# A change to a kernel

A Trainium2 kernel in raw Bass. Each change is traced through the code before it is run; then its result is given, and at the end why.

## The inputs

From the reference program:

~~~python
D_MODEL = 1024
BATCH = 1
SEQ = 256
DEPTH = 2
D_MIX = D_MODEL
HEAD_DIM = 64
RET_HEADS = 4
RET_WIDTH = RET_HEADS * HEAD_DIM
RET_CHUNK = 128
ROPE_BASE = 10000.0
NSA_HEADS = 8
NSA_KV_HEADS = 2
NSA_GROUP = NSA_HEADS // NSA_KV_HEADS
NSA_WIDTH = NSA_HEADS * HEAD_DIM
NSA_KV_WIDTH = NSA_KV_HEADS * HEAD_DIM
CMP_LEN = 32
CMP_STRIDE = 16
SEL_LEN = 64
N_SELECT = 16
WINDOW = 512
NSA_QBLOCK = 64
N_BRANCH = 3
FORCE_SCORE = 1.0e4
LRU_WIDTH = D_MIX - RET_WIDTH - NSA_WIDTH
LRU_BLOCKS = 4
LRU_BLOCK_DIM = LRU_WIDTH // LRU_BLOCKS
CONV_WIDTH = 4
LRU_C = 8.0
DEEPNORM_ALPHA = (2.0 * DEPTH) ** 0.25
DEEPNORM_BETA = (8.0 * DEPTH) ** -0.25
LN_EPS = 1e-5
IN_SIZES = (RET_WIDTH,) * 4 + (NSA_WIDTH,) + (NSA_KV_WIDTH,) * 6 + (NSA_WIDTH, NSA_HEADS * N_BRANCH, LRU_WIDTH, LRU_WIDTH)
D_IN = sum(IN_SIZES)
IN_SPLIT_POINTS = tuple(int(v) for v in np.cumsum(IN_SIZES)[:-1])
N_MIXERS = 2
DSW_GROUPS = ((128, 1), (512, 4), (2048, 16))
DSW_N_GROUPS = len(DSW_GROUPS)
def setup_inputs(seed=0):
    out = dict(first_inputs(seed))
    for name, value in second_inputs(seed + 1).items():
        if name != "x":
            out[name + "_2"] = value
    return out
def setup_inputs(seed=0):
    import zlib
    import numpy as np
    out = dict(_drawn_inputs(seed))
    spreads = {}
    factors = {'nsa_cmp_pos': 4.6,
     'lru_conv_b': 4.727,
     'lru_b_a': 8.0,
     'lru_b_x': 8.0,
     'norm_mix_2': 6.167,
     'norm_ffn_2': 3.516,
     'a_q_gain_2': 8.0,
     'a_k_gain_2': 8.0,
     'b_q_gain_2': 8.0,
     'b_k_gain_2': 8.0}
    for name, (base, spread) in spreads.items():
        noise = np.random.default_rng([zlib.crc32(name.encode()), seed]).standard_normal(out[name].shape)
        drawn = base * np.exp(spread * noise) if base else spread * noise
        out[name] = __import__('jax').numpy.asarray(drawn.astype(out[name].dtype))
    for name, factor in factors.items():
        out[name] = (out[name] * factor).astype(out[name].dtype)
    return out
~~~

## The kernel

This version passes the check below. Parts that the changes do not touch are left out, as marked.

~~~python
import math
from contextlib import ExitStack
import numpy as np
import concourse.bass as bass
from concourse import mybir
S = 256
TT = S // 128
D = 1024
KD = D // 128
HD = 64
LAYERS = 2
D_IN = 3352
# ... lines 13 to 15 left out
ALPHA = (2.0 * LAYERS) ** 0.25
# ... lines 17 to 55 left out
def build(nc, dram, out):
    F = mybir.dt.float32
    FR = mybir.dt.float32r
# ... lines 59 to 62 left out
    BLOCKS = []
    FIRST = {}
    def add_blocks(name, w, row0, rows, col_list, form, use):
        FIRST.setdefault(name, len(BLOCKS))
        for c0, n in col_list:
            BLOCKS.append(dict(w=w, row0=row0, kts=rows // 128, c0=c0, n=n, form=form, use=use,
                               first=True, last=True, act0=0, name=name))
    IN_COLS = [(COL["nq"], 512), (COL["nkc"], 512), (COL["nkw"], 512), (2560, COL["lx"] - 2560)]
    for l in range(LAYERS):
# ... lines 72 to 76 left out
    def add_ffn(l):
        add_blocks(f"up{l}", dram["ffn_w1_2"][l], 0, D, [(512 * i, 512) for i in range(8)], "feat", "relu2")
        FIRST[f"down{l}"] = len(BLOCKS)
        for c in range(2):
            for k in range(4):
                BLOCKS.append(dict(w=dram["ffn_w2_2"][l], row0=k * D, kts=8, c0=512 * c, n=512, form="tok",
# ... lines 83 to 91 left out
    NB = len(BLOCKS)
    CHUNKS = [(b, j) for b in range(NB) for j in range(BLOCKS[b]["kts"] // 4)]
    CHUNK0 = [sum(x["kts"] // 4 for x in BLOCKS[:b]) for b in range(NB + 1)]
    RAW = 3
    RING = 4
    PAIRED = [FIRST["out0"], FIRST["in1"], FIRST["out1"], FIRST["dsw"]]
# ... lines 98 to 103 left out
    def freed(b, half):
        before = sum(d["last"] for d in BLOCKS[:b])
        return before - bank(b, half) + half + 1 if paired(b) else before + 1
    def used(c):
        return sum(j < BLOCKS[b]["kts"] // 4 - 1 for b, j in CHUNKS[:c + 1])
# ... lines 109 to 111 left out
    ACT0 = [sum(ACTS[:i]) // 2 for i in range(11)]
    TRANS0 = [sum(n // 2 - c for n, c in zip(ACTS[:i], LRU_CHUNK)) for i in range(10)]
# ... lines 114 to 122 left out
    EMPTIED = {c: (empties(*c), 1 + sum(empties(*o) == empties(*c) for o in ORDER[:i])) for i, c in enumerate(ORDER)}
# ... lines 124 to 126 left out
    with ctx:
        def sb(name, shape, dt=F):
            return ctx.enter_context(nc.sbuf_tensor(name, shape, dt))
        def sem(name):
            return ctx.enter_context(nc.semaphore(name))
# ... lines 132 to 135 left out
        w_raw = sb("w_raw", [128, RAW, 4, 512])
        w_hi = sb("w_hi", [128, RING, 4, 512], FR)
        w_lo = sb("w_lo", [128, RING, 4, 512], FR)
# ... lines 139 to 150 left out
        conv_w = sb("conv_w", [128, LAYERS, 2, 4])
        lru_v = sb("lru_v", [128, LAYERS, 4, 2])
        lru_hb = sb("lru_hb", [128, LAYERS, 2, 2])
        lru_sp = sb("lru_sp", [128, LAYERS * 2])
        lam_exp = sb("lam_exp", [128, LAYERS * 2])
        lam_p = sb("lam_p", [128, 4, LAYERS * 2])
# ... lines 157 to 159 left out
        gate_w = sb("gate_w", [128, LAYERS, 2, 2, 128])
# ... lines 161 to 169 left out
        with nc.sbuf_tensor("area", [128, AREA], F) as area:
# ... lines 171 to 210 left out
        ln_f = cut(12288, 16, "p (v k) -> p v k", v=2)
        ln_fs = cut(12304, 16, "p (v k) -> p v k", v=2)
        qkv = cut(0, 9216, "p (t n) -> p t n", t=TT)
        sq = [cut(at, 1024, "p (t n) -> p t n", t=TT) for at in (9216, 13312)]
        stage = cut(10240, 3072, "p (s c n) -> p s c n", s=2, c=6)
        big_P = cut(13312, 2304, "p (s n) -> p s n", s=2)
        big_PT = cut(15616, 1536, "p (s n) -> p s n", s=4)
        bias_T = cut(17152, 1536, "p (s n) -> p s n", s=2)
        hot = cut(TT * 2840 + 4608, 1536, "p (k n) -> p k n", k=4)
        vec = cut(TT * 2840 + 6144, 1536, "p (k n) -> p k n", k=4)
        ps = [ctx.enter_context(nc.psum_tensor(f"ps{i}", [128, 512], F)) for i in (0, 1)]
        ps23 = ctx.enter_context(nc.psum_tensor("ps23", [128, 1024], F))
        ps4, ps5, ps6, ps7 = [ctx.enter_context(nc.psum_tensor(f"ps{i}", [128, 512], F)) for i in (4, 5, 6, 7)]
        tr_bank = [ps4, ps5]
        nsa_bank = [ps4, ps5, ps23[:, 0:512], ps23[:, 512:1024], ps6, ps7]
        act_bank = [ps4, ps5, ps23[:, 0:512], ps23[:, 512:1024]]
        bias_vec = nc.dram_tensor("bias_vec", [4, 16, 384], F, kind="Internal").ap()
# ... lines 228 to 233 stand in the diff
        consts_in = sem("consts_in")
        ident_in = sem("ident_in")
        x_in = [sem("x_in0"), sem("x_in1")]
        hot_in = sem("hot_in")
        gatew_zero = sem("gatew_zero")
        relb_in = sem("relb_in")
        relb_one = sem("relb_one")
        cw_in = sem("cw_in")
        ln_in = sem("ln_in")
        y_ready = sem("y_ready")
        ln_norm = sem("ln_norm")
        ln_fs_done = sem("ln_fs_done")
        scaled_done = sem("scaled_done")
        at_ps = sem("at_ps")
        at_hi = sem("at_hi")
        at_lo = sem("at_lo")
        vec_ps = sem("vec_ps")
# ... lines 251 to 303 left out
        dve_step = sem("dve_step")
# ... lines 305 to 309 left out
                 "up0": FFN0_U, "moba": MOBA_U, "mobao": MOBA_Y, "up1": FFN1_U}
        def y_bank(i):
            return (ps23[:, 0:512], ps23[:, 512:1024], ps4, ps5)[i]
        def bank_of(a, i):
            return y_bank(i) if a in (Y0, Y1, DSW_Y, MOBA_Y) else act_bank[i]
        def t_bank(ph, u, g):
            return (ps4, ps5, ps[0])[g] if ph == 2 else ps4 if ph < 2 else tr_bank[u % 2]
        def stage_plan(ph, p):
            first = p < 2
            b23 = (ps4, ps5) if first else (ps[0], ps[1])
            if ph == 3:
                return [(b23[c], [0], c) for c in range(2)]
            return [(tr_bank[c], [0, 1], c) for c in range(2)] + [(b23[c], [2], c) for c in range(2)]
        USED_BY = ["in0", "out0", "in1", "out1", "dsw", "dswo", "up0", "moba", "mobao", "up1"]
        last_block = {}
        for b, d in enumerate(BLOCKS):
            last_block[d["name"]] = b
        def blocks(name):
# ... lines 328 to 333 stand in the diff
        def tiles(b, half):
            return Y_ORDER if BLOCKS[b]["use"] == "deepnorm" and half == 0 else list(range(BLOCKS[b]["kts"]))
        def split_after(b, half):
            c = CHUNK0[b + 1] - 1 if half else CHUNK0[b]
            return [c + RING] if c + RING < len(CHUNKS) and (half or BLOCKS[b]["kts"] == 8) else []
        HIDDEN0 = {0: 0, 1: 16}
        AHEAD_A = [2, 1] + [2] * 12 + [0, 2]
        AHEAD_B = [3, 0] + [2] * 12 + [0, 2]
        block = ctx.enter_context(nc.Block())
        @block.sync
        def _(sp):
# ... lines 345 to 351 stand in the diff
            rows = out[0].rearrange("(t p) d -> p t d", p=128)
            for half in range(2):
                sp.wait_ge(acc_free[half], free_count(NB) - 1)
            sp.dma_start(rows[:, :, 0:512], x[:, :, 0:512]).then_inc(out_done, 16)
            for half in range(2):
                sp.wait_ge(acc_free[half], free_count(NB))
                sp.dma_start(rows[:, half, 512:1024], x[:, half, 512:1024]).then_inc(out_done, 16)
# ... lines 359 to 364 stand in the diff
                    pool.wait_ge(lru_y, l)
                    pool.wait_ge(ret_done, l)
                for v in range(2):
                    pool.dma_start(cw[:, v], dram["nsa_cmp_w"][l, v].rearrange("(m q) e -> q m e", q=128)).then_inc(cw_in, 16)
                for v in range(2):
                    for e in range(2):
                        pool.dma_start(cmp_pos[64 * e:64 * e + 64, v, :],
                                       dram["nsa_cmp_pos"][l, v].rearrange("(m e) d -> e d m", e=2)[e]).then_inc(cw_in, 16)
                if l == 0:
                    pool.wait_ge(vec_sb, 1)
                    pool.dma_start(bias_vec[0:3, 0:8].rearrange("k h m -> h k m"), vec[0:8, 0:3, :]).then_inc(vec_out, 16)
                    pool.dma_start(bias_vec[3, 0:16], vec[0:16, 3, :]).then_inc(vec_out, 16)
                b = FIRST[f"in{l}"] + 1
                for half in range(2):
                    pool.wait_ge(acc_free[half], free_count(b) + 1)
                pool.wait_ge(relb_one, 1)
                for v in range(2):
                    c0 = COL[("nkc", "nvc")[v]]
# ... lines 383 to 386 left out
                if l == 0:
                    for m in range(LAYERS):
# ... lines 389 to 392 left out
                    for m in range(LAYERS):
# ... lines 394 to 402 left out
            pool.wait_ge(w_hi_done, 2)
            with nc.allow_non_contiguous_dma(reason="vectors of one element per partition"):
                pool.dma_start(hot[0:33], dram["c_hot"]).then_inc(hot_in, 16)
                pool.dma_start(relb[0:32, :], dram["rel_bias_2"]).then_inc(relb_in, 16)
                for dst, src in ((rope, "c_rope"), (decay, "c_decay"),
                                 (causal, "c_causal"), (cmp_mask, "c_cmp_mask"), (cmp_any, "c_cmp_any"),
                                 (head_of, "c_head_of"), (half_of, "c_half_of"), (rep, "c_rep")):
                    n = len(dst.shape)
                    pool.dma_start(dst[tuple([slice(None)] * n)], dram[src]).then_inc(consts_in, 16)
                compression_operands(0)
                for i, nm in enumerate(("a_q_gain_2", "a_k_gain_2", "b_q_gain_2", "b_k_gain_2")):
                    for e in range(2):
                        pool.dma_start(qk_g[64 * e:64 * e + 64, i:i + 1], dram[nm][0].rearrange("(p o) -> p o", o=1)).then_inc(small_in, 16)
                for l in range(LAYERS):
                    pool.dma_start(norm_g[:, l], dram["norm_mix_2"][l].rearrange("(c p) -> p c", p=128)).then_inc(small_in, 16)
                    pool.dma_start(norm_g[:, 2 + l], dram["norm_ffn_2"][l].rearrange("(c p) -> p c", p=128)).then_inc(small_in, 16)
                for l in range(LAYERS):
                    if l:
                        compression_operands(l)
                    pool.wait_ge(y_ready, 2 * l + 2)
                    pool.wait_ge(lru_y, l + 1)
# ... lines 424 to 429 stand in the diff
                        pool.wait_ge(x_new, TT * LAYERS)
                        pool.wait_ge(vec_out, 32)
                    elif u == DSW_HEADS or u == DSW_HEADS + 1:
                        for half in range(2):
                            pool.wait_ge(acc_free[half], free_count(FIRST["moba"]))
                    else:
                        pool.wait_ge(ttr_done, g - 2 + 1)
                    if u < DSW_HEADS:
                        src = bass.AP(bias_vec.tensor, u * 384, [[1, 128], [16 * 384, 3], [1, S]])
                        dst = bias_T[:, u % 2, :].rearrange("p (g n) -> p g n", g=3)
                    else:
                        src = bass.AP(bias_vec.tensor, (3 * 16 + u - DSW_HEADS) * 384, [[1, 128], [1, S]])
                        dst = bias_T[:, u % 2, 0:S]
                    pool.dma_start(dst, src).then_inc(bias_in[u % 2], 16)
        SMALL = 16 * (8 + LAYERS * 2)
        @block.tensor
        def _(pe):
            def operand(b, half, k):
                name = BLOCKS[b]["name"]
                if name.startswith("down") and half == 0:
                    pe.wait_ge(hl_done, HIDDEN0[int(name[-1])] + (BLOCKS[b]["act0"] + k) // 2 + 1)
                elif name in ("in1", "dsw") and b == FIRST[name]:
                    pe.wait_ge(at_lo, ACT0[NEEDS[name]] + 2 * half + k // 4 + 1)
                elif name in ("out0", "out1") and b == FIRST[name] and half == 0:
                    pe.wait_ge(at_lo, ACT0[NEEDS[name]] + Y_ORDER.index(k) // 2 + 1)
                elif b == FIRST[name] and half == 0:
                    a = NEEDS[name]
                    pe.wait_ge(at_lo, min(ACT0[a] + LRU_CHUNK[a] + k // 2 + 1, ACT0[a + 1]))
            def token_steps(b, half, ks):
                d = BLOCKS[b]
                n = d["n"]
                hidden = d["name"].startswith("down")
                o = ps[bank(b, half)][:, 0:n]
                order = tiles(b, half)
                for k in ks:
                    c = CHUNK0[b] + k // 4
                    first, last = d["first"] and k == order[0], d["last"] and k == order[-1]
# ... lines 467 to 473 stand in the diff
                        ah = h_hi[:, d["act0"] + k, 128 * half:128 * half + 128]
                        al = h_lo[:, d["act0"] + k, 128 * half:128 * half + 128]
                    else:
                        ah = act_hi[:, k, 128 * half:128 * half + 128]
                        al = act_lo[:, k, 128 * half:128 * half + 128]
                    wh, wl = w_hi[:, c % RING, k % 4, 0:n], w_lo[:, c % RING, k % 4, 0:n]
                    pe.matmul(o, ah, wh, start=first, stop=False)
                    pe.matmul(o, ah, wl, start=False, stop=False)
                    mm = pe.matmul(o, al, wh, start=False, stop=last)
                    if k == order[-1]:
                        mm.then_inc(acc_ready, 1)
                    elif half == 1 and k % 4 == 3:
                        mm.then_inc(w_used, 1)
                    yield
            def tokens(b, half, ks):
                for _ in token_steps(b, half, ks):
                    pass
# ... lines 491 to 497 stand in the diff
                    o = ps[f // 2][:, (f % 2) * S:(f % 2) * S + S]
                    cols = slice(128 * f, 128 * f + 128)
                    for k in range(4 * j, 4 * j + 4):
                        if f == 0 and k % 2 == 0:
                            operand(b, 0, k)
                        wh, wl = w_hi[:, c % RING, k % 4, cols], w_lo[:, c % RING, k % 4, cols]
                        early = k < 4 and d["use"] == "relu2"
                        ah = early_acts[:, 0, k, :] if early else act_hi[:, k, :]
                        al = early_acts[:, 1, k, :] if early else act_lo[:, k, :]
                        pe.matmul(o, wh, ah, start=k == 0 and f % 2 == 0, stop=False)
                        pe.matmul(o, wh, al, start=False, stop=False)
                        mm = pe.matmul(o, wl, ah, start=False, stop=k == 7 and f % 2 == 1)
                        if k == 4 * j + 3:
                            if j == 1 and f % 2 == 1:
                                mm.then_inc(acc_ready, 1)
                            elif j == 0 and f == 3:
                                mm.then_inc(w_used, 1)
# ... lines 515 to 520 left out
            def chunk_steps(b, j):
                if BLOCKS[b]["form"] == "feat":
# ... lines 523 to 526 left out
            def part(b, j, halfway=None):
                if BLOCKS[b]["form"] == "feat":
                    features(b, j, halfway)
                    return
                ks = range(4 * j, 4 * j + 4) if BLOCKS[b]["kts"] == 8 else range(2 * j, 2 * j + 2)
# ... lines 532 to 563 left out
            def residual_acts(name, part):
                for t in range(TT):
                    pe.wait_ge(acc_free[t], free_count(last_block[name]) + part)
# ... lines 567 to 621 left out
            def retention_output(l):
                pe.wait_ge(rs_sb, RET_HEADS * l + RET_HEADS)
                for half in range(2):
                    pe.wait_ge(acc_free[half], free_count(FIRST[f"out{l}"]))
# ... lines 626 to 725 left out
            def attention(ph, units):
                pairs = units // 2
                for half in range(2):
                    pe.wait_ge(acc_free[half], free_count(FIRST[("dswo", "mobao")[ph - 2]]))
                for u in range(units):
# ... lines 731 to 733 left out
                    if u + 2 < units:
# ... lines 735 to 741 left out
                    if u == units - 2 and ph != 2:
                        transpose_acts(Y_OF[ph], y, 0, (0,))
                    if u == units - 1:
                        transpose_acts(Y_OF[ph], y, 0, (1,) if ph != 2 else (0,))
                    unit(ph, u, "output")
            def nsa_transposes(l, chunks, before):
                for half in range(2):
                    pe.wait_ge(acc_free[half], free_count(FIRST[f"in{l}"] + before))
# ... lines 750 to 795 left out
            def lru_gates(l):
                pe.wait_ge(gate_in, 16 * 8 * LAYERS)
# ... lines 798 to 803 left out
            def hybrid(l):
                gemms(f"in{l}", 2)
                f, o = FIRST[f"in{l}"], FIRST[f"out{l}"]
# ... lines 807 to 852 left out
            for l in range(LAYERS):
# ... lines 854 to 867 left out
        def _(act):
            def split_hi(c):
                b, j = CHUNKS[c]
                n = BLOCKS[b]["n"]
                act.wait_ge(w_arrived[c % RAW], 16 * (c // RAW + 1))
                if c >= RING:
                    was, part = CHUNKS[c - RING]
                    if part < BLOCKS[was]["kts"] // 4 - 1:
                        act.wait_ge(w_used, used(c - RING))
                    else:
                        act.wait_ge(acc_ready, ready(was, 1))
                act.activation(w_hi[:, c % RING, :, 0:n], w_raw[:, c % RAW, :, 0:n], ACT.Copy).then_inc(w_hi_done, 1)
# ... lines 880 to 883 left out
            def take(b, half):
                d = BLOCKS[b]
# ... lines 886 to 892 left out
                if d["use"] == "proj":
                    dst = proj if d["name"].startswith("in") else qkv
                    if dst is proj and d["c0"] == COL["nq"]:
                        act.activation(dst[:, half, d["c0"]:d["c0"] + n].rearrange("p (j g d) -> p g j d", j=4, g=2),
                                       ps[at].rearrange("p (g j d) -> p g j d", j=4, g=2), ACT.Copy).then_inc(acc_free[at], 1)
                    else:
                        act.activation(dst[:, half, d["c0"]:d["c0"] + n], ps[at][:, 0:n], ACT.Copy,
                                       scale=1.0 if dst is proj else rstd[:, 0, half:half + 1]).then_inc(acc_free[at], 1)
                if d["use"] == "qk":
                    i = b - FIRST["dsw"] if d["name"] == "dsw" else 6 + b - FIRST["moba"]
# ... lines 903 to 905 left out
                    act.activation(sq[i % 2][:, half, :], ps[at][:, :], ACT.Square).then_inc(acc_free[at], 1)
                if d["use"] == "lru":
                    act.activation(lru_T[:, 2 * half:2 * half + 2, :].rearrange("p c n -> p (c n)"), ps[at][:, :], ACT.Copy).then_inc(acc_free[at], 1)
                if d["use"] == "relu2":
                    l = int(d["name"][-1])
                    g = HIDDEN0[l] + 2 * (b - FIRST[d["name"]]) + half
                    if g >= 2:
                        act.wait_ge(h_done, g - 1)
                    act.activation(y[:, 0, 512 * (g % 2):512 * (g % 2) + 512], ps[at][:, :], ACT.Relu).then_inc(acc_free[at], 1)
            def after_half(b, half, also=None):
                if half == 0 and b == 0:
                    take(b, 0)
                    split_hi(RING - 1)
                elif half == 0:
                    if also:
                        also()
                    splits(b, 0)
                    take(b, 0)
                else:
# ... lines 925 to 927 left out
                    if b == 0:
                        splits(b, 0)
                    splits(b, 1)
                if BLOCKS[b]["use"] == "relu2":
                    l = int(BLOCKS[b]["name"][-1])
                    hidden_hi(HIDDEN0[l] + 2 * (b - FIRST[BLOCKS[b]["name"]]) + half)
            def after_pair(b, begin=None):
# ... lines 935 to 938 left out
                splits(b, 0)
                take(b, 1)
                splits(b, 1)
                splits(b + 1, 0)
                take(b + 1, 1)
                splits(b + 1, 1)
            def splits(b, half):
                for c in split_after(b, half):
                    split_hi(c)
# ... lines 948 to 998 left out
            def units(ph, n, hooks={}, start=None):
# ... lines 1000 to 1058 left out
            def hybrid(l):
                gemms(f"in{l}", 2)
                b = FIRST[f"in{l}"] + 2
                splits(b, 0)
# ... lines 1063 to 1068 left out
                splits(b, 1)
                units(l, 16, start="both")
                def gates():
                    for half in range(2):
                        act.wait_ge(acc_free[half], free_count(b + 2))
                    act.activation(y[:, :, 256:768], proj[:, :, COL["ng"]:COL["ng"] + 512], ACT.Tanh, scale=0.5)
                    act.activation(gate_c[:, :, :], proj[:, :, COL["ngl"]:COL["ngl"] + 24], ACT.Tanh, scale=0.5).then_inc(tanh_done, 1)
                def retention_gate():
                    for half in range(2):
                        act.wait_ge(acc_free[half], free_count(b + 5))
                    act.activation(y[:, :, 0:256], proj[:, :, COL["rg"]:COL["rg"] + 256], ACT.Tanh, scale=0.5).then_inc(tanh_done, 1)
                def hook1():
                    take(b + 1, 0)
                    take(b + 1, 1)
                    gates()
                def hook4():
                    if l == 0:
                        act.wait_ge(lam_abs, 1)
                        act.activation(lam_exp[:, :], lam_exp[:, :], ACT.Exp, scale=-1.0).then_inc(lam_e, 1)
# ... lines 1088 to 1094 stand in the diff
                    take(b + 2, 1)
                def hook7():
                    lru_gates(l)
                def hook8():
                    take(b + 3, 0)
                    splits(b + 3, 0)
                def hook9():
                    lru_decay(l)
                    take(b + 3, 1)
                def hook11():
                    act.wait_ge(stg_ps, STG0[l] + 7)
                    act.activation(ret_T[:, 0:2, :].rearrange("p c n -> p (c n)"), ps7[:, :], ACT.Copy).then_inc(stg_a, 1)
                    lru_root(l)
                def hook12():
                    take(b + 4, 0)
# ... lines 1110 to 1122 stand in the diff
                a, i = (Y0, Y1)[l], Y_TILES[n]
                act.wait_ge(at_ps, TRANS0[a] + n + 1)
                act.activation(act_hi[:, 2 * i:2 * i + 2, :].rearrange("p k n -> p (k n)"), y_bank(n)[:, :], ACT.Copy).then_inc(at_hi, 1)
            lru_gate_out = y[:, :, 768:1024]
            def lru_gates(l):
                act.wait_ge(lru_z, l + 1)
                for i in range(2):
                    for c in range(2):
                        act.activation(lru_w[:, 1 + i, c, :], (ps7, ps5)[i][:, S * c:S * c + S], ACT.Tanh,
                                       bias=lru_hb[:, l, i, c:c + 1], scale=0.5)
                act.activation(lru_gate_out, lru_T[:, 2:4, :], ACT.Tanh, scale=0.5).then_inc(lru_th, 1)
            def lru_decay(l):
                act.wait_ge(lru_nla, l + 1)
                nla = lru_w[:, 1, :, :].rearrange("p c n -> p (c n)")
                act.activation(lru_w[:, 0, :, :].rearrange("p c n -> p (c n)"), nla, ACT.Exp, scale=-1.0)
                act.activation(lru_w[:, 3, :, :].rearrange("p c n -> p (c n)"), nla, ACT.Tanh).then_inc(lru_at, 1)
            def lru_root(l):
                act.wait_ge(lru_v2, l + 1)
                v2 = lru_w[:, 3, :, :].rearrange("p c n -> p (c n)")
                act.activation(v2, v2, ACT.Sqrt).then_inc(lru_m, 1)
            def lru_operand(l):
                act.wait_ge(lru_y, l + 1)
                act.wait_ge(acc_ready, 2 * last_block[f"in{l}"] + 2)
                act.activation(act_hi[:, 6:8, :].rearrange("p c n -> p (c n)"), lru_w[:, 1, :, :].rearrange("p c n -> p (c n)"), ACT.Copy).then_inc(at_hi, 1)
            def square_sums(i):
                if i:
                    for half in range(2):
                        act.wait_ge(acc_free[half], free_count(FIRST[("", "up0", "moba", "up1")[i]]))
                for t in range(TT):
                    if i == 0:
                        act.wait_ge(x_new, TT * (LAYERS - 1) + t + 1)
# ... lines 1154 to 1163 left out
            for c in range(1, RING - 1):
                split_hi(c)
            for l in range(LAYERS):
                hybrid(l)
                for t in range(TT):
                    splits(FIRST[f"out{l}"] + t, 0)
                    splits(FIRST[f"out{l}"] + t, 1)
                    normalized_scaled(l, t)
            gemms("dsw", begin=lambda: square_sums(0), also={(7, 0): lambda: units(2, DSW_HEADS, start="stage"), (7, 1): lambda: units(2, DSW_HEADS, start="first"),
                                                             (8, 0): lambda: units(2, DSW_HEADS, start="second")})
            units(2, DSW_HEADS)
            acts_hi(DSW_Y, 4, chunks=(1,))
            gemms("dswo", also={(1, 0): lambda: acts_hi(FFN0_U, KD, 2, (0, 1), False)})
            gemms("up0", also={(0, 0): lambda: residual_rest(FFN0_U, 2, 1)})
            gemms("down0", also={(7, 0): lambda: acts_hi(MOBA_U, KD, 1, (0, 1), False)})
            gemms("moba", also={(0, 0): lambda: residual_rest(MOBA_U, 1, 2), (4, 1): lambda: units(3, MOBA_HEADS, start="stage"),
                                (5, 0): lambda: units(3, MOBA_HEADS, start="first"), (5, 1): lambda: units(3, MOBA_HEADS, start="second")})
            units(3, MOBA_HEADS)
            acts_hi(MOBA_Y, KD, chunks=(2, 3))
            gemms("mobao", also={(1, 0): lambda: acts_hi(FFN1_U, KD, 3, (0, 1), False)})
            gemms("up1", also={(0, 0): lambda: residual_rest(FFN1_U, 3, 3)})
            gemms("down1")
        @block.vector
        def _(dve):
            steps = [0]
            def done(ins):
                steps[0] += 1
                ins.then_inc(dve_step, 1)
                dve.wait_ge(dve_step, steps[0])
# ... lines 1193 to 1198 stand in the diff
                hi = w_hi[:, c % RING, :, 0:n]
                lo = w_lo[:, c % RING, :, 0:n]
                dve.tensor_tensor(lo, w_raw[:, c % RAW, :, 0:n], hi.bitcast(F), ALU.subtract).then_inc(w_lo_done, 1)
            def rsqrt(v, scale, eps, o, finish=None):
                n = v.shape[-1]
                m, a, c = st[:, 2, 0:n], st[:, 3, 0:n], st[:, 4, 0:n]
                done(dve.tensor_scalar(m, v, scale, eps, ALU.mult, ALU.add))
                done(dve.tensor_scalar(a.bitcast(I32), m.bitcast(I32), 1, None, ALU.logical_shift_right))
                done(dve.tensor_scalar(o.bitcast(I32), a.bitcast(I32), -1.0, float(0x5F3759DF), ALU.mult, ALU.add))
                for i in range(3):
                    done(dve.tensor_tensor(a, o, o, ALU.mult))
                    done(dve.scalar_tensor_tensor(out=c, in0=a, scalar=-0.5, in1=m, op0=ALU.mult, op1=ALU.mult))
                    (finish if finish and i == 2 else done)(dve.scalar_tensor_tensor(out=o, in0=c, scalar=1.5, in1=o, op0=ALU.add, op1=ALU.mult))
            def take(b, half):
                d = BLOCKS[b]
                n = d["n"]
                if not d["last"]:
                    return
                at = bank(b, half)
                if d["use"] in ("deepnorm", "residual"):
                    dve.wait_ge(acc_ready, ready(b, half))
                    r = x[:, half, d["c0"]:d["c0"] + n]
                    if d["use"] == "deepnorm":
                        dve.scalar_tensor_tensor(out=r, in0=r, scalar=ALPHA, in1=ps[at][:, 0:n],
                                                 op0=ALU.mult, op1=ALU.add).then_inc(acc_free[at], 1)
                    else:
                        w = rstd[:, 1, half:half + 1] if d["name"].startswith("down") else 1.0
                        dve.scalar_tensor_tensor(out=r, in0=ps[at][:, 0:n], scalar=w, in1=r,
                                                 op0=ALU.mult, op1=ALU.add).then_inc(acc_free[at], 1)
                if d["use"] == "qk" and half == 1:
                    for t in range(TT):
                        dve.wait_ge(acc_free[bank(b, t)], freed(b, t))
                    i = b - FIRST[d["name"]]
# ... lines 1232 to 1238 left out
                if d["use"] == "relu2":
                    l = int(d["name"][-1])
                    g = HIDDEN0[l] + 2 * (b - FIRST[d["name"]]) + half
                    dve.wait_ge(acc_free[at], freed(b, half))
                    r = y[:, 0, 512 * (g % 2):512 * (g % 2) + 512]
                    dve.tensor_tensor(y[:, 1, 512 * (g % 2):512 * (g % 2) + 512], r, r, ALU.mult).then_inc(h_done, 1)
            def hidden_lo(g):
# ... lines 1246 to 1248 left out
                dve.tensor_tensor(h_lo[:, k:k + 2, :].rearrange(flat), y[:, 1, 512 * (g % 2):512 * (g % 2) + 512],
                                  h_hi[:, k:k + 2, :].rearrange(flat).bitcast(F), ALU.subtract).then_inc(hl_done, 1)
            def after_half(b, half, also=None):
                if half == 0 and b == 0:
                    take(b, 0)
                    split_lo(RING - 1)
                elif half == 0:
                    if also:
                        also()
                    splits(b, 0)
                    take(b, 0)
                else:
# ... lines 1261 to 1263 left out
                    if b == 0:
                        splits(b, 0)
                    splits(b, 1)
                if BLOCKS[b]["use"] == "relu2":
                    l = int(BLOCKS[b]["name"][-1])
                    hidden_lo(HIDDEN0[l] + 2 * (b - FIRST[BLOCKS[b]["name"]]) + half)
            def after_pair(b, begin=None):
# ... lines 1271 to 1274 left out
                splits(b, 0)
                take(b, 1)
                splits(b, 1)
                splits(b + 1, 0)
                take(b + 1, 1)
                splits(b + 1, 1)
            def splits(b, half):
                for c in split_after(b, half):
                    split_lo(c)
# ... lines 1284 to 1295 left out
            def lru_params():
                dve.wait_ge(lru_in, 16 * 6 * LAYERS)
                done(dve.tensor_scalar(lru_hb[:, :, :, :], lru_v[:, :, 1:3, :], 0.5, None, ALU.mult))
                lam = lru_v[:, :, 3, :]
                le = lam_exp[:, :].rearrange("p (l c) -> p l c", l=LAYERS)
# ... lines 1301 to 1311 left out
                done(dve.tensor_scalar(lam_p[:, 3].rearrange("p (l c) -> p l c", l=LAYERS), lam, -1.0, 0.0, ALU.mult, ALU.max))
                done(dve.tensor_scalar(lam_p[:, 3], lam_p[:, 3], 4.0, None, ALU.mult))
                done(dve.scalar_tensor_tensor(out=lru_sp[:, :], in0=pl, scalar=8.0, in1=lam_p[:, 3], op0=ALU.mult, op1=ALU.add))
            def acts_lo(a, kts, gain=None, chunks=None):
                for i in range(kts // 2) if chunks is None else chunks:
                    dve.wait_ge(at_hi, ACT0[a] + LRU_CHUNK[a] + i + 1)
                    if gain is None:
                        hi = act_hi[:, 2 * i:2 * i + 2, :].rearrange("p k n -> p (k n)").bitcast(F)
                        lo = act_lo[:, 2 * i:2 * i + 2, :].rearrange("p k n -> p (k n)")
                        dve.tensor_tensor(lo, bank_of(a, i)[:, :], hi, ALU.subtract).then_inc(at_lo, 1)
                    else:
                        early = a in (FFN0_U, FFN1_U) and i < 2
                        hi, lo = (early_acts[:, 0], early_acts[:, 1]) if early else (act_hi, act_lo)
                        for k in (2 * i, 2 * i + 1):
                            ins = dve.scalar_tensor_tensor(
                                out=lo[:, k, :], in0=act_bank[i][:, S * (k % 2):S * (k % 2) + S],
                                scalar=norm_g[:, gain, k:k + 1], in1=hi[:, k, :].bitcast(F),
                                op0=ALU.mult, op1=ALU.subtract)
# ... lines 1330 to 1333 left out
            def rotate():
# ... lines 1335 to 1342 left out
                for e in range(2):
                    ins = dve.tensor_tensor(part(rot, 0, e), part(rot, 0, e), part(rot_b, 0, e), (ALU.subtract, ALU.add)[e])
                ins.then_inc(rot_done, 1)
            def units(ph, n, hooks={}, start=None):
# ... lines 1347 to 1464 left out
            def retention_norm(l, step):
                if step == 0:
# ... lines 1467 to 1469 left out
                    dve.tensor_tensor(cen, ret_o, spread(st[:, 1, 0:1], [(1, 8), (0, HD)]), ALU.subtract).then_inc(ro_used, 1)
# ... lines 1471 to 1511 left out
            def compressed_logits(l):
# ... lines 1513 to 1518 left out
                dve.tensor_tensor(rows, rows, spread(st[:, 0, 0:1], [(1, 16), (0, 16)]), ALU.subtract).then_inc(cmp_l, 1)
# ... lines 1520 to 1536 left out
            def hybrid(l):
                gemms(f"in{l}", 2, begin=(lambda: scale_residual(0)) if l else None)
                b = FIRST[f"in{l}"] + 2
                splits(b, 0)
                dve.wait_ge(vec_out, 32)
                dve.wait_ge(consts_in, 16 * 8)
                nsa_transposed(l, (1, 3))
                splits(b, 1)
                units(l, 16, start="both")
                compression_rows(l)
                def hook0():
                    nsa_transposed(l, (5,))
                    splits(b + 1, 0)
                def hook2():
                    compressed_operands(l)
                    dve.wait_ge(tanh_done, 2 * l + 1)
                    done(dve.tensor_scalar(gate_c[:, :, :], gate_c[:, :, :], 1.0, 0.25, ALU.add, ALU.mult))
                    splits(b + 1, 1)
# ... lines 1555 to 1564 stand in the diff
                def hook6():
                    compressed_output(l)
                    lru_conv(l, 1)
                def hook10():
                    for half in range(2):
                        dve.wait_ge(acc_free[half], free_count(b + 4))
                    rotate()
                    lru_square(l)
                def hook11():
                    dve.wait_ge(stg_ps, STG0[l] + 8)
                    dve.tensor_copy(ret_T[:, 2:4, :].rearrange("p c n -> p (c n)"), ps5[:, :]).then_inc(stg_d, 1)
                    splits(b + 3, 1)
                def hook12():
                    decay_scores(l, 0)
                    decay_scores(l, 1)
                    lru_scan(l, 0)
                    lru_scan(l, 1)
                def hook13():
                    decay_scores(l, 2)
# ... lines 1584 to 1594 stand in the diff
                units(l, 16, {0: hook0, 1: lambda: compressed_rows(l), 2: hook2, 3: hook3, 4: hook4, 5: hook5, 6: hook6,
                              7: lambda: splits(b + 2, 1), 8: lambda: lru_gate(l), 9: lambda: splits(b + 3, 0),
                              10: hook10, 11: hook11, 12: hook12, 13: hook13, 14: hook14, 15: hook15})
                mixed_lo(l, 1)
                if l == 0:
                    gain_products()
                mixed_lo(l, 2)
            def mixed_lo(l, n):
                a, i = (Y0, Y1)[l], Y_TILES[n]
                dve.wait_ge(at_hi, ACT0[a] + LRU_CHUNK[a] + n + 1)
                dve.tensor_tensor(act_lo[:, 2 * i:2 * i + 2, :].rearrange("p k n -> p (k n)"), y_bank(n)[:, :],
                                  act_hi[:, 2 * i:2 * i + 2, :].rearrange("p k n -> p (k n)").bitcast(F), ALU.subtract).then_inc(at_lo, 1)
            lru_gate_out = y[:, :, 768:1024]
            flat_lru = [lru_w[:, i].rearrange("p c n -> p (c n)") for i in range(4)]
            def lru_conv(l, c):
                xc = lru_w[:, 0]
                w = conv_w[:, l, c]
                xv = lru_T[:, c, :]
                done(dve.tensor_scalar(xc[:, c, :], xv, w[:, 3:4], lru_v[:, l, 0, c:c + 1], ALU.mult, ALU.add))
                for s in (1, 2, 3):
                    ins = dve.scalar_tensor_tensor(out=xc[:, c, s:S], in0=xv[:, 0:S - s], scalar=w[:, 3 - s:4 - s],
                                                   in1=xc[:, c, s:S], op0=ALU.mult, op1=ALU.add)
                    if s < 3:
                        done(ins)
                ins.then_inc(lru_xc, 1)
            def lru_gate(l):
                dve.wait_ge(lru_th, l + 1)
                xc, th_r, ti = flat_lru[0], lru_w[:, 1], flat_lru[2]
                dve.scalar_tensor_tensor(out=ti, in0=ti, scalar=1.0, in1=xc, op0=ALU.add, op1=ALU.mult)
                for c in range(2):
                    ins = dve.tensor_scalar(th_r[:, c, :], th_r[:, c, :], 1.0, lru_sp[:, 2 * l + c:2 * l + c + 1], ALU.add, ALU.mult)
                ins.then_inc(lru_nla, 1)
                done(dve.scalar_tensor_tensor(out=lru_gate_out, in0=lru_gate_out, scalar=1.0, in1=lru_T[:, 2:4, :], op0=ALU.add, op1=ALU.mult))
            def lru_square(l):
                a, rf, tf = flat_lru[0], flat_lru[1], flat_lru[3]
                dve.wait_ge(lru_at, l + 1)
# ... lines 1631 to 1640 left out
            def lru_operand(l):
                dve.wait_ge(at_hi, ACT0[2 * l + 1] + 1)
                dve.wait_ge(lru_y, l + 1)
                dve.tensor_tensor(act_lo[:, 6:8, :].rearrange("p c n -> p (c n)"), flat_lru[1],
                                  act_hi[:, 6:8, :].rearrange("p c n -> p (c n)").bitcast(F), ALU.subtract).then_inc(at_lo, 1)
            def deepnorm(l, t, c):
                b = FIRST[f"out{l}"] + c
                take(b, t)
                dve.wait_ge(acc_free[c], freed(b, t))
                done(dve.bn_stats(bn[:, t, 6 * c:6 * c + 6], x[:, t, 512 * c:512 * c + 512]))
            def layer_norm(l):
                b = FIRST[f"out{l}"]
# ... lines 1653 to 1658 left out
                splits(b, 0)
                deepnorm(l, 1, 0)
                splits(b, 1)
# ... lines 1662 to 1664 left out
                splits(b + 1, 0)
                splits(b + 1, 1)
# ... lines 1667 to 1669 left out
            def normalize(l, t):
                done(dve.bn_aggr(mv[:, t, :], bn[:, t, :]))
                rsqrt(mv[:, t, 1:2], 1.0, 1e-5, st[:, 1, t:t + 1])
                dve.tensor_scalar(x[:, t, :], x[:, t, :], mv[:, t, 0:1], st[:, 1, t:t + 1],
                                  ALU.subtract, ALU.mult).then_inc(ln_norm, 1)
            def normalized_split(l, t):
                a = (X1, DSW_U)[l]
                for i in (2 * t, 2 * t + 1):
# ... lines 1678 to 1681 left out
                    dve.tensor_tensor(lo, scaled, hi.bitcast(F), ALU.subtract).then_inc(at_lo, 1)
# ... lines 1683 to 1693 left out
            split_lo(0)
            acts_lo(X0, KD, chunks=(2, 3))
            for c in range(1, RING - 1):
                split_lo(c)
            for l in range(LAYERS):
                hybrid(l)
                layer_norm(l)
            gemms("dsw", begin=lambda: rms(0), also={(7, 0): lambda: units(2, DSW_HEADS, start="stage"), (7, 1): lambda: units(2, DSW_HEADS, start="first"),
                                                     (8, 0): lambda: units(2, DSW_HEADS, start="second")})
            units(2, DSW_HEADS)
# ... lines 1704 to 1707 left out
            gemms("moba", also={(0, 0): lambda: residual_rest(MOBA_U, 1, 2), (4, 1): lambda: units(3, MOBA_HEADS, start="stage"),
                                (5, 0): lambda: units(3, MOBA_HEADS, start="first"), (5, 1): lambda: units(3, MOBA_HEADS, start="second")})
            units(3, MOBA_HEADS)
# ... lines 1711 to 1727 left out
~~~

## The check

Each version is built for the chip and then run in the instruction-level simulator with its race detector on. The run must end, and the outputs must be finite and agree with the reference within bounds. A version can fail by a data race, a semaphore race, a deadlock, NaN or inf, wrong values, a read of memory that it has not written, or a refusal by the build. The simulator fills memory that was never written with NaN and refuses most reads of bytes that still belong to an earlier tile.

## Change 1, to the kernel above

~~~diff
--- before.py
+++ after.py
@@ -228,6 +228,7 @@
         w_arrived = [sem(f"w_arrived{i}") for i in range(RAW)]
         w_hi_done = sem("w_hi_done")
         w_lo_done = sem("w_lo_done")
+        w_lo_pool = sem("w_lo_pool")
         w_used = sem("w_used")
         acc_ready = sem("acc_ready")
         acc_free = [sem("acc_free0"), sem("acc_free1")]
@@ -328,6 +329,10 @@
             return range(FIRST[name], last_block[name] + 1)
         def free_count(b):
             return sum(d["last"] for d in BLOCKS[:b])
+        ON_POOL = sorted(CHUNK0[FIRST[f"out{l}"]] + i for l in range(LAYERS) for i in (6, 7))
+        def low_part(c):
+            on_pool = sum(p <= c for p in ON_POOL)
+            return (w_lo_pool, on_pool) if c in ON_POOL else (w_lo_done, c + 1 - on_pool)
         BIAS_BLOCK = 0
         Y_TILES = [1, 0, 2]
         Y_ORDER = [6, 7, 2, 3, 0, 1, 4, 5]
@@ -345,7 +350,7 @@
             for c, (b, j) in enumerate(CHUNKS):
                 d = BLOCKS[b]
                 if c >= RAW:
-                    sp.wait_ge(w_lo_done, c - RAW + 1)
+                    sp.wait_ge(*low_part(c - RAW))
                 r0 = d["row0"] + 512 * j
                 src = d["w"][r0:r0 + 512, d["c0"]:d["c0"] + d["n"]].rearrange("(k p) n -> p k n", p=128)
                 sp.dma_start(w_raw[:, c % RAW, :, 0:d["n"]], src).then_inc(w_arrived[c % RAW], 16)
@@ -359,6 +364,12 @@
             sp.wait_ge(out_done, 16 * 3)
         @block.gpsimd
         def _(pool):
+            def split_lo(c):
+                b, j = CHUNKS[c]
+                n = BLOCKS[b]["n"]
+                pool.wait_ge(w_hi_done, c + 1)
+                pool.tensor_tensor(w_lo[:, c % RING, :, 0:n], w_raw[:, c % RAW, :, 0:n], w_hi[:, c % RING, :, 0:n].bitcast(F),
+                                   ALU.subtract).then_inc(w_lo_pool, 1)
             def compression_operands(l):
                 if l:
                     pool.wait_ge(y_ready, 2 * l)
@@ -424,6 +435,8 @@
                     for i, nm in enumerate(("ln_g", "ln_b")):
                         pool.dma_start(ln_v[:, i, :], dram[nm][l].partition_broadcast(128)).then_inc(ln_in, 16)
                         pool.dma_start(ln_f[:, i, :], dram[nm][l].rearrange("(c p) -> p c", p=128)).then_inc(ln_in, 16)
+                    for i in (6, 7):
+                        split_lo(CHUNK0[FIRST[f"out{l}"]] + i)
                 for u in range(DSW_HEADS + MOBA_HEADS):
                     g = UNIT0[2] + u
                     if u < 2:
@@ -467,7 +480,7 @@
                     if first and freed(b, half) > 1:
                         pe.wait_ge(acc_free[bank(b, half)], freed(b, half) - 1)
                     if half == 0 and k == [t for t in order if t // 4 == k // 4][0]:
-                        pe.wait_ge(w_lo_done, c + 1)
+                        pe.wait_ge(*low_part(c))
                     if k % 2 == 0:
                         operand(b, half, k)
                     if hidden:
@@ -491,7 +504,7 @@
             def feature_steps(b, j):
                 d = BLOCKS[b]
                 c = CHUNK0[b] + j
-                pe.wait_ge(w_lo_done, c + 1)
+                pe.wait_ge(*low_part(c))
                 for f in range(4):
                     if j == 0 and f % 2 == 0:
                         pe.wait_ge(acc_free[f // 2], freed(b, f // 2) - 1)
@@ -1088,7 +1101,6 @@
                     act.wait_ge(cmp_l, l + 1)
                     act.activation(cmp_L, cmp_L, ACT.Exp).then_inc(cmp_p, 1)
                     take(b + 2, 0)
-                    splits(b + 2, 0)
                 def hook5():
                     act.wait_ge(cmp_t, l + 1)
                     act.activation(cmp_PT, ps7[:, 0:256], ACT.Copy).then_inc(cmp_pt, 1)
@@ -1110,13 +1122,11 @@
                     splits(b + 4, 0)
                 def hook13():
                     take(b + 4, 1)
+                    lru_operand(l)
                     retention_gate()
-                def hook14():
-                    lru_operand(l)
-                    splits(b + 4, 1)
-                units(l, 16, {0: lambda: splits(b + 1, 0), 1: hook1, 2: lambda: splits(b + 1, 1), 4: hook4, 5: hook5,
+                units(l, 16, {0: lambda: splits(b + 1, 0), 1: hook1, 2: lambda: splits(b + 1, 1), 3: lambda: splits(b + 2, 0), 4: hook4, 5: hook5,
                               6: lambda: splits(b + 2, 1), 7: hook7, 8: hook8, 9: hook9, 10: lambda: splits(b + 3, 1), 11: hook11,
-                              12: hook12, 13: hook13, 14: hook14, 15: lambda: mixed_hi(l, 0)})
+                              12: hook12, 13: hook13, 14: lambda: splits(b + 4, 1), 15: lambda: mixed_hi(l, 0)})
                 mixed_hi(l, 1)
                 mixed_hi(l, 2)
             def mixed_hi(l, n):
@@ -1193,6 +1203,8 @@
             def spread(ap, dims):
                 return bass.AP(ap.tensor, ap.offset, [ap.ap[0], *[list(d) for d in dims]])
             def split_lo(c):
+                if c in ON_POOL:
+                    return
                 b, j = CHUNKS[c]
                 n = BLOCKS[b]["n"]
                 dve.wait_ge(w_hi_done, c + 1)
@@ -1555,10 +1567,10 @@
                 def hook3():
                     compressed_logits(l)
                     gate_silu(l, 256, 512, COL["ng"])
+                    splits(b + 2, 0)
                 def hook4():
                     if l == 0:
                         lru_params()
-                    splits(b + 2, 0)
                 def hook5():
                     compressed_weights(l)
                     lru_conv(l, 0)
@@ -1584,11 +1596,11 @@
                     decay_scores(l, 3)
                     splits(b + 4, 0)
                 def hook14():
+                    lru_operand(l)
                     dve.wait_ge(tanh_done, 2 * l + 2)
                     done(gate_silu(l, 0, 256, COL["rg"]))
                     for step in range(4):
                         retention_norm(l, step)
-                    lru_operand(l)
                 def hook15():
                     splits(b + 4, 1)
                     mixed_lo(l, 0)
~~~

### Trace

1. The diff, hunk by hunk.
 - A new semaphore `w_lo_pool`.
 - `ON_POOL` and `low_part(c)`, which return a semaphore and a count for each chunk.
 - SP waits on `low_part(c - RAW)` before refilling `w_raw`.
 - GpSimd gets its own `split_lo`: it reads `w_raw` and `w_hi` and writes `w_lo`.
 - GpSimd calls it twice per layer, after the `ln_in` DMAs.
 - PE waits on `low_part(c)` in the token and feature forms.
 - ScalarE moves `splits(b + 2, 0)` from hook 4 to hook 3.
 - ScalarE moves `lru_operand` into hook 13, ahead of `retention_gate`; hook 14 keeps `splits(b + 4, 1)`.
 - VectorE `split_lo` returns at once for `ON_POOL` chunks.
 - VectorE moves `splits(b + 2, 0)` to the end of hook 3, and `lru_operand` to the front of hook 14.

2. Which chunks are in `ON_POOL`? The hybrid code uses `b = FIRST[in]+2` up to `b + 4`, so an `in` has 7 blocks of 2 chunks. `out` has two blocks of 8 k tiles, from `deepnorm(l, t, c)` with `FIRST + c`. This gives in0 chunks 0..13, out0 14..17, in1 18..31, out1 32..35, dsw from 36. `ON_POOL` is then [20, 21, 38, 39]: the second block of in1 and the second block of dsw.

3. Counts. For c=19, `on_pool` is 0, giving `w_lo_done` 20. For c=20 the wait is `w_lo_pool` 1, and for c=21 it is 2. For c=22 it is `w_lo_done` 23-2=21. VectorE has by then made increments for chunks 0..19 and 22, which is 21. For c=38, 39 the pool counts are 3 and 4; for c=40 it is 41-4=37, and VectorE has made 41-4. Each semaphore has a single incrementing engine, in chunk order, so no wait can be met by a foreign increment.

4. Does the GpSimd write to `w_lo` find the slot free? Chunk 20 is slot 0, last held by chunk 16. `pool.wait_ge(w_hi_done, 21)` follows ScalarE's `split_hi(20)`. That instruction waited for `w_used` (or `acc_ready`) of chunk 16, so PE has finished reading both halves of slot 0. PE had waited for chunk 16's low part, so VectorE's old write is ordered as well. Inputs: `split_hi(20)` waited for `w_arrived` of slot 20%3=2 and wrote `w_hi`, so both are covered by the same wait.

5. The reverse direction. SP refills raw slot 2 with chunk 23 only after `low_part(20)` = `w_lo_pool` 1, and that subtraction had waited for ScalarE's read. Chunk 24 overwrites `w_hi` and `w_lo` slot 0 after PE used chunk 20, and PE waited `w_lo_pool` 1 at the first k of that chunk. PE waits once per chunk (`k == [...][0]`), so no chunk relies on its neighbour. The two GpSimd subtractions touch slots 0 and 1 (chunks 20 and 21), so neither reads what the other wrote. The Trainium skill's GPSIMD page warns that consecutive Pool instructions are no barrier between cores. Here nothing passes from one to the next, and consumers wait on the instruction's own increment.

6. Legality. The operands are SBUF fp32, with a float32r output, and partitions 0..127 throughout. The Trainium skill's GPSIMD page lists elementwise `tensor_tensor` there, slower than VectorE; PSUM is barred, and no operand is in PSUM. Port sharing costs time only. The added semaphore needs one of the 256 on the core, of which some are reserved; the full list is in left-out lines.

7. Can GpSimd's blocking wait close a cycle? For l=0 it stands at `w_hi_done` 21, then 22. Its preceding `ln_in` DMAs are already issued, so layer normalisation is not starved. Chunk 20 is split by ScalarE in `splits(FIRST["out0"] + 1, 0)`, which needs chunk 16 consumed and raw chunk 20 loaded. The load needs `low_part(17)`, a VectorE chunk. Chunk 21 needs `low_part(18)`, also VectorE, in `splits(b, 0)` of `layer_norm(0)`. Before them comes `normalized_scaled(0, 0)`, fed by VectorE. None of these awaits the l=1 compression DMAs, which come next in GpSimd's queue. Chunk 23's load waits for `w_lo_pool` 1, which then comes freely. The l=1 compression loads concern in1's later work, after chunk 21. No cycle.

8. For l=1, GpSimd waits at `w_hi_done` 39 and 40, after the l=1 `ln` DMAs. The bias loads behind it wait for `x_new` 4 anyway, or serve attention units that start in dsw block 7. Chunks 38, 39 are split during out1. Closed.

9. VectorE loses its waits for `w_hi_done` 21, 22, 39, 40. Did any later VectorE access lean on them? In `layer_norm` they sit beside `deepnorm`, whose `take` waits `acc_ready` itself. `normalized_split` has left-out lines; its own `lo` writes go to the activation operand, and nothing printed shows an operand guarded only by `w_hi_done`.

10. `splits(b + 2, 0)` in hook 3. The chunk is CHUNK0[b+2]+4 (26 for l=1). ScalarE waits for `w_used` of chunk 22, raised by PE at j=0, f=3 of the feature form. Is that reachable before ScalarE's hook 4? The j=0 part needs the banks freed by `take(b + 1, ...)` in hook 1 and its weights, already split. Raw chunk 26 needs `low_part(23)`, split before hook 3. PE's placement of that part is in left-out lines 807 to 852. The hook 5 consumer `lru_conv(l, 0)` and the hook 4 `take(b + 2, 0)`, which needs j=1, put j=0 earlier. No printed line makes j=0 need ScalarE hook 4.

11. Ordering around it: VectorE's hook 3 runs `compressed_logits`, which raises `cmp_l`, before its new wait. ScalarE's `cmp_l` wait is in hook 4, after its split. Chunk order remains hook 2 `splits(b+1,1)`, then hook 3, then hook 6, on both engines, so `w_hi_done` counts stay right. `lru_params` moving relative to the split touches no ring buffer; its `lam_e` exchange with ScalarE hook 4 is unchanged.

12. `lru_operand` on ScalarE in hook 13 waits `lru_y` l+1, which pairs with `lru_scan` in VectorE hook 12 (its body is left out). Hook 12 needs `lru_m` from ScalarE hook 11, not hook 13. The `acc_ready` wait is 2*last_block+2, the count that the preceding `take(b + 4, 1)` corresponds to. So `act_hi[:, 6:8]` is overwritten only after every in-projection matmul.

13. VectorE hook 14 now starts by waiting `at_hi` ACT0+1, raised in ScalarE hook 13. It already waited for `tanh_done` 2l+2 from that hook, so the dependency is not new in kind. `act_lo[:, 6:8]` is protected by the same at_hi chain. The first `at_hi` and `at_lo` increments of the operand still precede `mixed_hi` and `mixed_lo`. `retention_gate` writes `y[:, :, 0:256]`, disjoint from `lru_w`, and `gate_silu` still waits `tanh_done`.

14. Weighing: no fault was followed to a failure. The riskiest new access is GpSimd's write of `w_lo[:, c % RING]`, closed by `pool.wait_ge(w_hi_done, c + 1)` behind `split_hi`'s wait on chunk c-4. The remaining doubt is PE's unseen placement of the b+2 part against hook 3. The forecast is a pass.

Verdict before the run: it passes the check (chance of passing: 84 in 100).

### Result

The version failed with a data race.

~~~text
RaceCondition: Single-core race (core 0)
READ(area) without proper synchronization with prior op WRITE(area) which is Activation instruction #58, but this READ is only synchronized with Activation instructions through #57.
Prior Instruction I-6426 : ACT Activation wait:S[acc_ready]>=9 out=[dt.float32@area_set+16432:[[19008, 128], [1, 512]]] in=[dt.float32@ps0_set:[[512, 128], [1, 512]], 0, 1, 0] func=ActivationFunctionType.Copy  update:S[acc_free0]++1
Current Instruction I-7745 : DVE TensorScalarPtr wait:S[dve_step]>=25 out=[dt.float32@area_set+8240:[[19008, 128], [1, 256]]] in=[dt.float32@area_set+16432:[[19008, 128], [1, 256]], dt.float32@conv_w_set+3:[[16, 128], [1, 1]], dt.float32@lru_v_set:[[16, 128], [1, 1]]] op0=AluOpType.mult reverse0=False op1=AluOpType.add reverse1=False apply_transpose=False is_tensor_scalar_addr=False is_scalar_tensor_tensor=False is_tensor_tensor_scan=False negate_second_output=False  update:S[dve_step]++1
~~~

## Trying a fix

VectorE's first operation of `lru_conv(l, 0)` reads `lru_T` at `area_set+16432`, which ScalarE's Copy #58 wrote. That Copy waits for `acc_ready` 9, which is block 4, half 0: `take(b + 2, 0)` in hook 4 of layer 0. VectorE is ordered only through #57, likely the Exp that raises `cmp_p`. Before the change ScalarE ran `take(b + 2, 0)` and then `splits(b + 2, 0)`, so VectorE's `w_hi_done` wait in its own hook 4 covered the take as well. Moving ScalarE's split to hook 3 puts that increment before the take. A repair has to supply a wait on the take's own increment, `acc_free[0]`. Placed before `lru_conv(l, 0)`, it keeps the early split and also serves `lru_conv(l, 1)`, whose row the same Copy wrote. Rows 2 and 3 remain covered by `lru_th`.

~~~diff
--- before.py
+++ after.py
@@ -1574,4 +1574,5 @@
                 def hook5():
                     compressed_weights(l)
+                    dve.wait_ge(acc_free[bank(b + 2, 0)], freed(b + 2, 0))
                     lru_conv(l, 0)
                 def hook6():
~~~

The wait counts the Copy itself, so both convolutions follow it in both layers, and it restores the ScalarE order that the old split wait gave. Later increments of `acc_free[0]` come after the counted ones. ScalarE's take needs `cmp_l` and `lam_abs`, which VectorE raises earlier, so no new cycle appears. What remains is a hidden second fault: VectorE's skipped waits for `w_hi_done` 21, 22, 39 and 40 may have covered accesses in left-out lines of `layer_norm`. A pass is likelier. Chance of passing: 80 in 100.

The patched version passed the check.

The run confirms that the patch cures the fault; the patched version was not run on a chip. The wait counts the Copy's own increment and keeps the early split, so it undoes no part of the change. A repair did not have to use the take's own increment: a wait on any ScalarE increment after the Copy, if it closes no cycle, would order the read too. The same wait could stand at the head of `lru_conv`, with the block written as `FIRST[f"in{l}"] + 4`, because the `b` of `hybrid` is not visible there. That VectorE raises `lam_abs` earlier rests on left-out lines. The second fault that the try expected from VectorE's skipped waits did not show in the passing run, though that hunk was not tested alone.

## Why change 1 failed

The rule behind the message: a read is ordered after a compute write on another engine by a wait on the increment of that write, or of a later compute instruction or explicit drain of the same engine, directly or through a chain of waits on other engines. Before the change, VectorE's `w_hi_done` wait for chunk 12, count 13, gave that order incidentally, for data that has nothing to do with weights. The Trainium skill's architecture page calls unsynchronised access by independent engines a real hazard, so a chip could read stale `lru_T`; the corruption was not run.

The trace in hindsight. Step 11 fell short: "`lru_params` moving relative to the split touches no ring buffer" is true, but not enough. It tested the moved split for ring slots, count order and the `cmp_l` and `lam_e` exchanges, not for other data that its wait covered. Step 10 even named "The hook 5 consumer `lru_conv(l, 0)`" and `take(b + 2, 0)`, but used them only to place PE's work. The printed `lru_conv` has no wait for ScalarE. Step 9 asked the right question, but only about the `ON_POOL` chunks.

Step 11 also put the third split in hook 6 "on both engines"; VectorE runs `splits(b + 2, 1)` in hook 7, though the chunk order still holds. Step 10 also miscounted. At l=1, `CHUNK0[b+2]` is 26, so the split chunk is 30; it waits for use of chunk 26, and its load for `low_part(27)`. Step 7's chunk 21 is split in `splits(b + 1, 1)`; `splits(b, 0)` and `splits(b, 1)` handle 18 and 19.

To carry over. When an increment that another engine waits for moves earlier, list every instruction of its engine that the old increment followed and the new one precedes, and the work of other engines that the waits among them cover. Then check that each later access that conflicts with one of them is still ordered by some other wait.
